# A change to a kernel

A Trainium2 kernel in Tile. Each change is traced through the code before it is run; then its result is given, and at the end why.

## The inputs

From the reference program:

~~~python
D_MODEL = 1024
BATCH = 1
SEQ = 1024
DEPTH = 1
N_MEM = 256
D_MIX = D_MODEL
ML_HEADS = 4
ML_DH = D_MIX // 2 // ML_HEADS
ML_W = ML_HEADS * ML_DH
ML_CHUNK = 64
CONV_W = 4
FX_HEADS = 8
FX_DH = (D_MIX - ML_W) // FX_HEADS
FX_W = FX_HEADS * FX_DH
Q_BLOCK = 128
X_HEADS = 4
X_DH = D_MODEL // X_HEADS
D_FF = 4 * D_MODEL
EPS = 1e-6
IN_SIZES = (2 * ML_W, ML_W, ML_W, ML_HEADS, ML_HEADS, FX_W, FX_W, FX_W, FX_HEADS)
IN_COLS = 4 * ML_W + 2 * ML_HEADS + 3 * FX_W + FX_HEADS
kernel_name = "hymba_mlstm_fox_hybrid"
_drawn_inputs = setup_inputs
def setup_inputs(seed: int = 0) -> dict:
    key = jax.random.key(seed)
    ks = jax.random.split(key, 24)
    f32 = jnp.float32
    def w(k, shape, fan_in):
        return jax.random.normal(k, shape, f32) * (fan_in ** -0.5)
    def gain(k, shape):
        return 1.0 + 0.1 * jax.random.normal(k, shape, f32)
    def small(k, shape):
        return 0.01 * jax.random.normal(k, shape, f32)
    return {
        "x": jax.random.normal(ks[0], (BATCH, SEQ, D_MODEL), f32),
        "mem": jax.random.normal(ks[1], (BATCH, N_MEM, D_MODEL), f32),
        "ln1": gain(ks[2], (DEPTH, D_MODEL)),
        "w_in": w(ks[3], (DEPTH, D_MODEL, IN_COLS), D_MODEL),
        "ml_conv_w": w(ks[4], (DEPTH, CONV_W, 2 * ML_W), CONV_W),
        "ml_conv_b": small(ks[5], (DEPTH, 2 * ML_W)),
        "ml_b_i": small(ks[6], (DEPTH, ML_HEADS)),
        "ml_b_f": 3.0 + 0.1 * jax.random.normal(ks[7], (DEPTH, ML_HEADS), f32),
        "ml_norm": gain(ks[8], (DEPTH, ML_W)),
        "fx_b_f": 3.0 + 0.1 * jax.random.normal(ks[9], (DEPTH, FX_HEADS), f32),
        "w_out": w(ks[10], (DEPTH, D_MIX, D_MODEL), D_MIX),
        "ln_x": gain(ks[11], (DEPTH, D_MODEL)),
        "ln_mem": gain(ks[12], (DEPTH, D_MODEL)),
        "w_xq": w(ks[13], (DEPTH, D_MODEL, D_MODEL), D_MODEL),
        "w_xkv": w(ks[14], (DEPTH, D_MODEL, 2 * D_MODEL), D_MODEL),
        "w_xo": w(ks[15], (DEPTH, D_MODEL, D_MODEL), D_MODEL),
        "ln2": gain(ks[16], (DEPTH, D_MODEL)),
        "w_ff1": w(ks[17], (DEPTH, D_MODEL, D_FF), D_MODEL),
        "w_ff2": w(ks[18], (DEPTH, D_FF, D_MODEL), D_FF),
        "ln_f": gain(ks[19], (D_MODEL,)),
    }
def setup_inputs(seed=0):
    import zlib
    import numpy as np
    out = dict(_drawn_inputs(seed))
    spreads = {}
    factors = {'ml_conv_b': 8.0,
     'ml_b_i': 64.0,
     'ml_b_f': 30.192,
     'fx_b_f': 31.696,
     'ln_x': 5.23,
     'ln_mem': 3.704}
    for name, (base, spread) in spreads.items():
        noise = np.random.default_rng([zlib.crc32(name.encode()), seed]).standard_normal(out[name].shape)
        drawn = base * np.exp(spread * noise) if base else spread * noise
        out[name] = __import__('jax').numpy.asarray(drawn.astype(out[name].dtype))
    for name, factor in factors.items():
        out[name] = (out[name] * factor).astype(out[name].dtype)
    return out
~~~

## The kernel

This version passes the check below. Parts that the changes do not touch are left out, as marked.

~~~python
from contextlib import ExitStack, contextmanager
import numpy as np
import concourse.bass as bass
import concourse.tile as tile
from concourse import mybir
from concourse._compat import with_exitstack
F32 = mybir.dt.float32
F32R = mybir.dt.float32r
AF = mybir.ActivationFunctionType
ALU = mybir.AluOpType
PSUM = bass.MemoryType.PSUM
DRAM = bass.MemoryType.DRAM
COMPUTE = (mybir.EngineType.PE, mybir.EngineType.Activation, mybir.EngineType.DVE, mybir.EngineType.Pool)
P = 128
T = 1024
TH = 512
D = 1024
KT = D // P
NM = 256
MLH = 4
FXH = 8
FXD = 64
XH = 4
DFF = 4096
KX = 1
CA, CB = {0: (2, 2), 1: (1, 2), 2: (1, 4)}[KX]
EPS = 1e-6
BIG = 1e30
def log1p_poly(degree=11):
    n = 400
    t = np.cos(np.pi * (np.arange(n) + 0.5) / n)
    x = (t + 1) / 2
    c = np.polynomial.chebyshev.Chebyshev.fit(x, np.log1p(x) / x, degree - 1, domain=[0, 1])
    return [float(v) for v in c.convert(kind=np.polynomial.Polynomial).coef[::-1]]
@with_exitstack
def hybrid_layer(ctx: ExitStack, tc: tile.TileContext, a: dict, out: bass.AP):
    nc = tc.nc
    v, s, g = nc.vector, nc.scalar, nc.gpsimd
    pool = ctx.enter_context(tc.tile_pool(name="sb", bufs=1))
    psum = ctx.enter_context(tc.tile_pool(name="ps", bufs=1, space=PSUM))
    dram = ctx.enter_context(tc.tile_pool(name="dr", bufs=1, space=DRAM))
    count = [0]
    def name(tag):
        count[0] += 1
        return f"{tag}_{count[0]}"
    def sb(tag, shape, bufs, dt=F32):
        return pool.tile(shape, dt, tag=tag, name=name(tag), bufs=bufs)
    def act(dt=F32R):
        return sb("act", [P, 8, TH], 7, dt)
    def quarters(dt=F32):
        t = act(dt).rearrange("p (i a) b -> p i (a b)", i=4)
        return [t[:, i] for i in range(4)]
    BUFS = dict(a=1, b=2, c=2, d=2, e=2, f=2, p=2, y=1)
    def w4(shape=(P, 1024), dt=F32):
        t = sb("w4", [P, 1024], 5, dt)[: shape[0]]
        return t.rearrange("p (a b) -> p a b", b=shape[2]) if len(shape) == 3 else t
    def z4():
        return sb("z4", [P, T + 3], 2)
# ... lines 59 to 65 stand in the diff
    def sc():
        return ps_tile("sc")
    def tp():
        return ps_tile("tp")
    def ov_():
        return ps_tile("ov")
    turn = [0]
    banks = ["mm", "tp", "m2", "tp"]
    def mm():
        tag = banks[turn[0] % len(banks)]
        turn[0] += 1
        return ps_tile(tag)
    def const(n, shape, dt=F32):
        return pool.tile(shape, dt, tag=n, name=n, bufs=1)
    load = nc.sync.dma_start
    ones = const("ones", [P, 1])
    g.memset(ones, 1.0)
    ident = const("ident", [P, P])
    g.memset(ident, 1.0)
    g.affine_select(out=ident, in_=ident, pattern=[[-1, P]], compare_op=ALU.is_equal, fill=0.0, base=0, channel_multiplier=1)
    BF16 = mybir.dt.bfloat16
    causal = const("causal", [P, TH], BF16)
    g.memset(causal, 0.0)
    g.affine_select(out=causal, in_=causal, pattern=[[-1, TH]], compare_op=ALU.is_ge, fill=-BIG, base=TH - P, channel_multiplier=1)
    half = const("half", [P, 8])
    g.memset(half, -0.5)
    vec = const("vec", [P, a["vec"].shape[1]])
    busy = ov_()
    for _ in range(15):
        nc.tensor.matmul(busy[:, :P], ident, ident, start=True, stop=True)
    def split(hi, lo, src, scale=None):
        if scale is None:
            s.activation(hi, src, AF.Copy)
            return v.tensor_tensor(out=lo, in0=src, in1=hi.bitcast(F32), op=ALU.subtract)
        else:
            s.activation(hi, src, AF.Copy, scale=scale)
            return v.scalar_tensor_tensor(out=lo, in0=src, scalar=scale, in1=hi.bitcast(F32), op0=ALU.mult, op1=ALU.subtract)
    spare = {}
    last_of = {}
    @contextmanager
    def in_order(engines=COMPUTE):
        traced = nc.cur_bb.bb.instructions
        last = traced[-1]
        yield
        start = next(k for k in reversed(range(len(traced))) if traced[k] is last) + 1
        for i in traced[start:]:
            if i.engine not in engines:
                continue
# ... lines 114 to 121 left out
    def rotate(*tags):
        spare[tags] = spare.get(tags, -1) + 1
        return w2(tags[spare[tags] % len(tags)])
    def weights(src, n=1024):
        return weight_parts(weight_load(src, n))
    def weight_load(src, n=1024):
        raw = sb("wr", [P, 1024], 2)[:, :n]
        load(raw, src)
        return raw
    def weight_parts(raw):
        n = raw.shape[1]
        hi = sb("wh", [P, 1024], 3, F32R)[:, :n]
        lo = sb("wl", [P, 1024], 3, F32R)[:, :n]
        split(hi, lo, raw)
        return hi, lo
    def mm3(ps, w, x, first, last, more=False):
        nc.tensor.matmul(ps, w[1], x[0], start=first, stop=False, skip_group_check=more)
        nc.tensor.matmul(ps, w[0], x[1], start=False, stop=False, skip_group_check=more)
        nc.tensor.matmul(ps, w[0], x[0], start=False, stop=last, skip_group_check=more)
    def both(pair, f):
        return f(pair[0]), f(pair[1])
    def rsqrt_cols(out_, sums, scale, n, over=None):
        var = col("var", n)
        if over is None:
            v.tensor_scalar(out=var, in0=sums, scalar1=scale, scalar2=EPS, op0=ALU.mult, op1=ALU.add)
        else:
            e = col("t", n)
            v.scalar_tensor_tensor(out=e, in0=over, scalar=EPS, in1=over, op0=ALU.mult, op1=ALU.mult)
            v.scalar_tensor_tensor(out=var, in0=sums, scalar=scale, in1=e, op0=ALU.mult, op1=ALU.add)
        y = col("y", n)
        g.tensor_tensor(out=y, in0=var, in1=half[:, :n], op=ALU.pow)
        t = col("t", n)
# ... lines 154 to 156 left out
    def spread(ps, cols, n):
        for t in range(n):
            nc.tensor.matmul(ps[:, t * P : (t + 1) * P], cols[:, t : t + 1].broadcast_to([P, P]), ident, start=True, stop=True)
    def sum_cols(ps, src, n):
        for t in range(n):
            nc.tensor.matmul(ps[:, t : t + 1], src[:, t * P : (t + 1) * P], ones, start=True, stop=True)
    def square_sum(acc, x, first, by=s, add=v):
        sq = acc if first else w2("c")[:, : x.shape[-1]]
        if by is s:
            s.activation(sq, x, AF.Square)
        else:
            by.tensor_tensor(out=sq, in0=x, in1=x, op=ALU.mult)
        if not first:
            add.tensor_tensor(out=acc, in0=sq, in1=acc, op=ALU.add)
    def rsqrt_sums(acc, r, nt, parts=1, bank=None, over=None):
        ps = (bank or ov_)()
        for t in range(nt):
            for e in range(parts):
                at = (e * nt + t) * P
                nc.tensor.matmul(ps[:, t : t + 1], acc[:, at : at + P], ones, start=e == 0, stop=e == parts - 1)
        rsqrt_cols(r, ps[:, :nt], 1.0 / D, nt, over)
    def rsqrt_row(acc, r, nt, parts=1, bank=None, over=None):
        rsqrt_sums(acc, r, nt, parts, bank, over)
        rb = (bank or ov_)()
        spread(rb, r, nt)
        return rb[:, : nt * P]
    rowd = dram.tile([4, T], F32, name="rowd")
    def to_row(dst, cols, n, at, bank=None):
        ps = (bank or ov_)()
        nc.tensor.transpose(ps[:n, :P], cols, ident)
        s.activation(dst[:n, :P], ps[:n, :P], AF.Copy)
        load(at.rearrange("o (t q) -> (o t) q", t=n), dst[:n, :P])
        w = min(dst.shape[1], n * P)
        return load(dst, at[:, :w].broadcast_to([P, w]))
    row = const("row", [P, T])
    rcol = const("rcol", [P, 8])
    def proj(w, x, tiles, kn=KT, order=None, into=None):
        wv = both(w, lambda t: t.rearrange("p (k c) -> p k c", k=kn))
        for half, n in order or [(hf, n) for n in range(tiles) for hf in range(2)]:
            ps = mm() if into is None else into
            for k in range(kn):
                mm3(ps, both(wv, lambda t: t[:, k, n * P : (n + 1) * P]), both(x[half], lambda t: t[:, k]), k == 0, k == kn - 1)
            yield n, half, ps
    VEC = {}
    at = 0
    for n_, w_ in (("ln1", 8), ("ln_x", 8), ("ln_mem", 8), ("ln2", 8), ("ln_f", 8), ("conv_w", 32), ("conv_b", 8), ("ml_norm", 4), ("b_i", 1), ("b_f", 1)):
        VEC[n_] = at
        at += w_
    load(vec, a["vec"])
    kxd = dram.tile([XH, P, 2, 2, NM], F32, name="kxd")
    vxd = dram.tile([XH, P, 2, 2, NM], F32, name="vxd")
    hmd = dram.tile([P, 2, KT, NM], F32, name="hmd")
    rcol_m = const("rcol_m", [P, 2])
    def mem_prepare():
        acc = w2("b")
        for i in range(KT // 2):
            raw = w2("ffde"[i])
            load(raw.rearrange("p (k c) -> p k c", k=2), a["mem"][:, 2 * i : 2 * i + 2])
            traced = len(nc.cur_bb.bb.instructions)
            square_sum(acc, raw, i == 0)
            hi = w2("p", dt=F32R)
            for e in range(2):
                c = slice(e * NM, e * NM + NM)
                gain = vec[:, VEC["ln_mem"] + 2 * i + e :][:, 0:1]
                split(hi[:, c], raw[:, c].bitcast(F32R), raw[:, c], gain)
# ... lines 222 to 229 left out
            for p_, t in enumerate((hi.bitcast(F32), raw)):
                load(hmd[:, p_, 2 * i : 2 * i + 2], t.rearrange("p (k c) -> p k c", k=2))
        rsqrt_sums(acc, rcol_m, 2, 2)
# ... lines 233 to 239 left out
    def mv_sink(t, c, ps):
        o = mv[c][:, t].rearrange("p (h e c) -> p h e c", h=2, e=2)
        split(o[:, :, 0], o[:, :, 1], ps.rearrange("p (h c) -> p h c", h=2), rcol[:, t : t + 1])
# ... lines 243 to 247 left out
    raws = [sb("wr", [P, 1024], 2) for _ in range(2)]
# ... lines 249 to 260 left out
    ws = [(sb("wh", [P, 1024], 3, F32R), sb("wl", [P, 1024], 3, F32R)) for _ in range(2)] + [(w4(dt=F32R), z4()[:, :1024].bitcast(F32R))]
    ws = [both(w, lambda z: z[:, : n * WV].rearrange("p (k c) -> p k c", k=n)) for w, n in zip(ws, (3, 3, 2))]
    tiles = [[ps_tile(t)[:, :WV] for t in ts] for ts in (("mm", "tp", "m2", "tp"), ("sc", "sc", "sc"))]
    def cut_x(hf, k):
        split(h[hf][0][:, k], h[hf][1][:, k], xs[hf][k], vec[:, VEC["ln1"] + k :][:, 0:1])
# ... lines 266 to 269 left out
    def cut_w(k):
        w = both(ws[k // 3], lambda z: z[:, k % 3, :256])
        split(*w, raws[k // 4][:, k % 4 * 256 : k % 4 * 256 + 256])
    def cut_gates(i):
        w = both(ws[i], lambda z: z[:, :, 256:])
        split(*w, wg_raw[:, 3 * i : min(3 * i + 3, KT)])
    wide = [w4() for _ in range(3)]
    pairs_ = lambda hf, k: (xa, xb)[hf][:, k - 1 : k + 1].rearrange("p a b -> p (a b)")
    def square_to(t, hf, k):
        s.activation(t, pairs_(hf, k), AF.Square)
# ... lines 280 to 282 left out
    GW = 12
    z, e, q, lf = (small[:, i:j].rearrange("p (t c) -> p t c", c=c) for i, j, c in ((0, 128, GC), (128, 224, GW), (224, 320, GW), (320, 416, GW)))
    def first_sink(hf, t):
        ps = tiles[hf][t]
# ... lines 287 to 300 left out
        cut_x(1, 0)
        add_to(wide[0], wide[2])
        cut_x(1, 1)
        add_to(wide[0], wide[1])
        for k in range(2, 6):
            cut_x(1, k)
        for k in range(KT):
            if k in (2, 3):
                cut_x(1, k + 4)
            if k == 2:
                square_to(wide[1], 1, 1)
            if k == 4:
                square_to(wide[2], 1, 3)
            first_values(1, k, range(3))
            if k == 1:
                rsqrt_sums(wide[0], rcol[:, 0:4], 4, 2)
            if 2 < k < 7:
                first_sink(0, k - 3)
            if k == 6:
                add_to(wide[1], wide[2])
                square_to(wide[0], 1, 5)
        square_to(wide[2], 1, 7)
        add_to(wide[1], wide[0])
        last_sum = add_to(wide[1], wide[2])
    tiles[1].append(ps_tile("mm")[:, :WV])
    for k in range(KT):
        first_values(1, k, (3,))
    rsqrt_sums(wide[1], rcol[:, 4:8], 4, 2)
    for t in range(4):
        first_sink(1, t)
    last_evicted = next(i for i in reversed(nc.cur_bb.bb.instructions) if i.engine == mybir.EngineType.Activation)
    def row_first():
        to_row(row, rcol, 8, rowd[0:1])
    ps = ov_()
    for to, n_, b in ((0, 4, "b_i"), (4, GW, "b_f")):
        nc.tensor.matmul(ps[:, to : to + n_], vec[:, VEC[b] : VEC[b] + 1].broadcast_to([P, P]), ident[:, 0:n_], start=True, stop=True)
    v.tensor_tensor(out=z, in0=z, in1=ps[:, :GC].rearrange("p (o c) -> p o c", o=1).broadcast_to([P, 8, GC]), op=ALU.add)
    zf = z[:, :, 4:]
    s.activation(e, zf, AF.Abs)
    s.activation(e, e, AF.Exp, scale=-1.0)
    poly = log1p_poly()
    v.tensor_scalar(out=q, in0=e, scalar1=poly[0], scalar2=poly[1], op0=ALU.mult, op1=ALU.add)
    v.tensor_tensor(out=q, in0=q, in1=e, op=ALU.mult)
    for c in poly[2:]:
        v.scalar_tensor_tensor(out=q, in0=q, scalar=c, in1=e, op0=ALU.add, op1=ALU.mult)
    v.scalar_tensor_tensor(out=lf, in0=zf, scalar=0.0, in1=q, op0=ALU.min, op1=ALU.subtract)
    steps, cum, rel, run = (t[:GW] for t in quarters())
    on = w4((GW, T))
# ... lines 349 to 355 stand in the diff
        for hf in range(2):
            ps = mm()
            for j in range(4):
                nc.tensor.transpose(ps[:GW, j * P : (j + 1) * P], lf[:, 4 * hf + j], ident)
            s.activation(steps[:, hf * TH : hf * TH + TH], ps[:GW], AF.Copy)
        for hf in range(2):
            ips.append(mm())
            for j in range(4):
                nc.tensor.transpose(ips[hf][:MLH, j * P : (j + 1) * P], z[:, 4 * hf + j, 0:MLH], ident)
        v.tensor_tensor_scan(out=cum, data0=on, data1=steps, initial=0.0, op0=ALU.mult, op1=ALU.add)
        for hf in range(2):
            c = slice(hf * TH, hf * TH + TH)
            v.tensor_tensor(out=rel[0:MLH, c], in0=ips[hf][:MLH], in1=cum[0:MLH, c], op=ALU.subtract)
        v.tensor_tensor_scan(out=run[0:MLH], data0=rel[0:MLH], data1=rel[0:MLH], initial=0.0, op0=ALU.max, op1=ALU.max)
        top = steps
        v.tensor_tensor(out=top[0:MLH], in0=cum[0:MLH], in1=run[0:MLH], op=ALU.add)
# ... lines 372 to 383 stand in the diff
            for p_ in range(2):
                load(decay[sign, p_], cut[p_].bitcast(F32))
    def token_major(w_src, sink, cs=(0, 1), between={}):
        for c in cs:
            ws = [both(weights(w_src[c, i]), lambda t: t.rearrange("p (k c) -> p k c", k=4)) for i in range(2)]
            for t in range(8):
                if t in between:
                    between[t]()
                hf, tt = divmod(t, 4)
                ps = mm()[:, 0:256]
                for k in range(KT):
                    x = both(h[hf], lambda z: z[:, k, tt * P : (tt + 1) * P])
                    mm3(ps, x, both(ws[k // 4], lambda z: z[:, k % 4]), k == 0, k == KT - 1)
                sink(t, c, ps)
    def conv_silu(n, hi, lo):
        w = weights(a["w_in"][n])
        z = z4()
        g.memset(z[:, 0:3], 0.0)
        for _, hf, ps in proj(w, h, 1):
            v.tensor_tensor(out=z[:, 3 + hf * TH : 3 + hf * TH + TH], in0=ps, in1=row[:, hf * TH : hf * TH + TH], op=ALU.mult)
        y = z4()[:, :T]
        cw = VEC["conv_w"] + 4 * n
        v.tensor_scalar(out=y, in0=z[:, 0:T], scalar1=vec[:, cw : cw + 1], scalar2=vec[:, VEC["conv_b"] + n : VEC["conv_b"] + n + 1], op0=ALU.mult, op1=ALU.add)
        for j in range(1, 4):
            v.scalar_tensor_tensor(out=y, in0=z[:, j : j + T], scalar=vec[:, cw + j : cw + j + 1], in1=y, op0=ALU.mult, op1=ALU.add)
        t = z[:, 0:T]
        s.activation(t, y, AF.Tanh, scale=0.5)
        v.scalar_tensor_tensor(out=y, in0=t, scalar=1.0, in1=y, op0=ALU.add, op1=ALU.mult)
        split(hi, lo, y, 0.5)
# ... lines 413 to 447 stand in the diff
    def carry(hd, q, y, m1, c, n_):
        e = w2("c")
        load(e, rows[hd : hd + 1, TH:].broadcast_to([P, TH]))
        s.activation(e, e, AF.Exp, bias=m1)
        ps = mm()
        mm3(ps, c, both(q, lambda t: t[:, TH:]), True, True)
        num, den = w2("f"), w2("b")
        v.tensor_tensor(out=num, in0=ps, in1=e, op=ALU.mult)
        v.scalar_tensor_tensor(out=den, in0=y[:, TH:], scalar=n_, in1=e, op0=ALU.mult, op1=ALU.mult)
# ... lines 457 to 467 stand in the diff
            num = ov_()
            acc = den1 if hf else w2("b")
            last = 4 * hf + 3
            for j in range(4 * hf, last + 1):
                d0 = j - 4 * hf
                c0 = min(d0 * P, 256)
                sp = sc()
                ks = both(k, lambda z: z[:, j * P : (j + 1) * P])
                mm3(sp[:, c0:], ks, both(q, lambda z: z[:, hf * TH + c0 : hf * TH + TH]), True, True)
                wt = acc if j == 0 else w2("c")
                s.activation(wt[:, c0:], nmb[:, c0:], AF.Exp, bias=gcol[:, j, hd : hd + 1])
                n_ = d0 * P + P - c0
                g.affine_select(out=wt[:, c0 : c0 + n_], in_=wt[:, c0 : c0 + n_], pattern=[[1, n_]], compare_op=ALU.is_ge, fill=0.0, base=c0 - d0 * P, channel_multiplier=-1)
                v.scalar_tensor_tensor(out=wt[:, c0:], in0=sp[:, c0:], scalar=float(P) ** -0.5, in1=wt[:, c0:], op0=ALU.mult, op1=ALU.mult)
                wh, wl = w2("d", dt=F32R), w2("e", dt=F32R)
                split(wh[:, c0:], wl[:, c0:], wt[:, c0:])
                if j:
# ... lines 485 to 520 stand in the diff
            v.scalar_tensor_tensor(out=y, in0=og[:, hf * TH : hf * TH + TH], scalar=1.0, in1=y, op0=ALU.add, op1=ALU.mult)
            yh, yl = w2("y", dt=F32R), y.bitcast(F32R)
            split(yh, yl, y, 0.5)
            load(mix[hf, 0, :, hd], yh.bitcast(F32))
            load(mix[hf, 1, :, hd], yl.bitcast(F32))
    fqk = dram.tile([2, 2, 4, P, T], F32, name="fqk")
    def fx_project(which, n):
        w = weights(a["w_in"][12 + 4 * which + n])
        for _, hf, ps in proj(w, h, 1):
            lo = w2("p")
            v.scalar_tensor_tensor(out=lo, in0=ps, scalar=1.0 if which else FXD ** -0.5, in1=row[:, hf * TH : hf * TH + TH], op0=ALU.mult, op1=ALU.mult)
            hi = w2("p", dt=F32R)
            split(hi, lo.bitcast(F32R), lo)
            load(fqk[which, 0, n, :, hf * TH : hf * TH + TH], hi.bitcast(F32))
            load(fqk[which, 1, n, :, hf * TH : hf * TH + TH], lo)
    fvd = dram.tile([FXH, P, 8, 2 * FXD], F32, name="fvd")
    def fv_sink(t, c, ps):
        o = rotate("b", "p", "c").bitcast(F32R).rearrange("p (h e c) -> p h e c", h=4, e=2)
        split(o[:, :, 0], o[:, :, 1], ps.rearrange("p (h c) -> p h c", h=4), rcol[:, t : t + 1])
        load(fvd[4 * c : 4 * c + 4, :, t].rearrange("h p c -> p h c"), o.bitcast(F32).rearrange("p h e c -> p h (e c)"))
    closing = iter(())
    def ml_project(hd):
        qk = quarters(F32R) if hd % 2 else [w4(dt=F32R) for _ in range(4)]
        q, k = qk[:2], qk[2:]
        yk = conv_silu(MLH + hd, *k)
        next(closing, None)
        fx_project(0, hd)
        next(closing, None)
        state = carried(hd, yk)
        next(closing, None)
        yq = conv_silu(hd, *q)
        fx_project(1, hd)
        sums = carry(hd, q, yq, *state)
        og = w4()
        for _, hf, ps in proj(weights(a["w_in"][8 + hd]), h, 1):
            o = og[:, hf * TH : hf * TH + TH]
            v.tensor_tensor(out=o, in0=ps, in1=row[:, hf * TH : hf * TH + TH], op=ALU.mult)
            s.activation(o, o, AF.Tanh, scale=0.5)
        return q, k, og, *sums
    banks[:] = ["tp", "m2", "tp", "sc", "mm", "sc", "sc"]
    turn[0] = 0
    token_major(a["w_mv"], mv_sink, (1,), {2: row_first, 4: gate_rows})
    gate_cols()
    banks[:] = ["mm", "tp", "m2", "tp"]
    with tc.issue_after(last_sum.ins):
        mem_prepare()
    ready = ml_project(0)
    for hd in range(MLH):
        closing = ml_head(hd, *ready)
        next(closing)
        if hd < MLH - 1:
            ready = ml_project(hd + 1)
    row_m = row[:, :NM]
    to_row(row_m, rcol_m, 2, rowd[1:2, :NM])
# ... lines 575 to 582 left out
    def fx_load(hd):
# ... lines 584 to 589 left out
        for at_, i, sign in ((0, 2, 0), (32, 3, 1)):
            coming.append((hs[at_ : at_ + 2, i], decay[sign, :, MLH + hd, :]))
    def fx_step():
        if coming:
            dst, src = coming.pop(0)
            load(dst.bitcast(F32), src)
    class Tile:
        def __init__(self, hd, i, pt):
            self.hd, self.i, self.pt = hd, i, pt
            self.wid = (i + 1) * P
            self.parts = [(c0, min(c0 + TH, self.wid)) for c0 in range(0, self.wid, TH)]
            self.mxs, self.dens = col("mx", 2), col("den", 2)
            self.ps = []
        def score(self, e):
            qs, kh, qs2, kl = (stacks[self.hd % 2][:, i] for i in range(4))
            it = slice(self.i * P, self.wid)
            c0, c1 = self.parts[e]
            c2 = max(c1, c0 + 256)
            sp = sc()
            nc.tensor.matmul(sp[:, : c2 - c0], qs2[:, it], kl[:, c0:c2], start=True, stop=False)
            nc.tensor.matmul(sp[:, : c2 - c0], qs[:, it], kh[:, c0:c2], start=False, stop=True)
            self.ps.append(sp[:, : c1 - c0])
        def top(self, e):
            ps = self.ps[e]
            if e + 1 < len(self.parts):
                v.tensor_reduce(out=self.mxs[:, e : e + 1], in_=ps, axis=mybir.AxisListType.X, op=ALU.max, negate=True)
            else:
                v.tensor_tensor_reduce(
# ... lines 618 to 620 left out
                    scale=-1.0,
# ... lines 622 to 624 left out
                    accum_out=self.mxs[:, e : e + 1],
                )
        def exp(self, e):
            s.activation(self.pt[:, slice(*self.parts[e])], self.ps[e], AF.Exp, bias=self.mxs[:, e : e + 1], scale=1.0 if e + 1 < len(self.parts) else -1.0, accum_out=self.dens[:, e : e + 1])
            if e:
                s.activation(self.mxs[:, 0:1], self.mxs[:, 0:1], AF.Exp, bias=self.mxs[:, 1:2], scale=-1.0)
        def scale(self):
            den = self.dens[:, 0:1]
            if len(self.parts) > 1:
                v.scalar_tensor_tensor(out=den, in0=den, scalar=self.mxs[:, 0:1], in1=self.dens[:, 1:2], op0=ALU.mult, op1=ALU.add)
            v.reciprocal(den, den)
            for e, c in enumerate(self.parts):
                x = self.pt[:, slice(*c)]
                g.tensor_scalar(out=x, in0=x, scalar1=den, scalar2=self.mxs[:, 0:1] if e + 1 < len(self.parts) else 1.0, op0=ALU.mult, op1=ALU.mult)
    cut_turn = [0]
    class Values:
# ... lines 641 to 644 left out
        def turn(self):
            self.ps = tp()
            for d in range(self.d0, 4):
                nc.tensor.transpose(self.ps[:, d * P : (d + 1) * P], self.pts[d][:, self.j * P : (self.j + 1) * P], ident)
        def cut(self):
            c = slice(self.d0 * P, TH)
            cut_turn[0] += 1
            if cut_turn[0] % 3:
                self.p = w2("d", dt=F32R), w2("e", dt=F32R)
# ... lines 654 to 660 left out
            split(ph[:, c], pl[:, c], self.ps[:, c])
        def add(self):
            c0 = min(self.d0 * P, 256)
            for t in self.p[::-1]:
                nc.tensor.matmul(self.ov[:, c0:], self.fv[:, self.j], t[:, c0:], start=self.j == 0 and t is self.p[1], stop=self.last and t is self.p[0])
    om = {}
    def fx_close(hd, hf, ov):
        if hd % 2 == 0:
            om[hf] = w2("f")
        rng = slice(hd % 2 * FXD, hd % 2 * FXD + FXD)
        t = w2("c")
        s.activation(t[0:FXD], ov[FXD:], AF.Copy)
        v.tensor_tensor(out=om[hf][rng], in0=ov[0:FXD], in1=t[0:FXD], op=ALU.add)
    def fx_store(hd, hf):
        if hd == FXH - 1:
            t = w4(dt=F32R)
            mix_fx[hf].append((t[:, :TH], t[:, TH:]))
            split(*mix_fx[hf][-1], om[hf])
            return
        hi, lo = w2("y", dt=F32R), om[hf].bitcast(F32R)
        split(hi, lo, om[hf])
        def store():
            load(mix[hf, 0, :, MLH + hd // 2], hi.bitcast(F32))
            load(mix[hf, 1, :, MLH + hd // 2], lo.bitcast(F32))
        late.append(store)
    rooms = {}
    def score_parts():
        for hd in range(FXH):
            for hf in range(2):
# ... lines 690 to 695 left out
                for d in range(4):
                    x = Tile(hd, 4 * hf + d, rooms[hd, hf][d])
                    for e in range(len(x.parts)):
                        yield x, e
# ... lines 700 to 705 left out
    def value_steps():
        fvs = {0: fv_load(0)}
        for hd in range(FXH):
            if hd == FXH - 1:
                mix_fx_in()
            for hf in range(2):
                ov = ov_()
                for j in range(4 * hf + 4):
                    yield Values(hd, hf, j, rooms[hd, hf], fvs[hd], ov)
# ... lines 715 to 718 left out
    x1d = dram.tile([2, P, KT, TH], F32, name="x1d")
# ... lines 720 to 723 left out
    def key_unit(n):
        def run(ws):
            w = both(ws[0], lambda t: t.rearrange("p (k c) -> p k c", k=KT))
            ps = mm()
            for k in range(KT):
                mm3(ps[:, :NM], both(w, lambda t: t[:, k]), (hm[:, 0, k], hm[:, 1, k]), k == 0, k == KT - 1)
                yield 1.5, k == KT - 1, lambda: sink(ps)
        def sink(ps):
            t = rotate(*ROOM).rearrange("p (e c) -> p e c", e=2)
            v.tensor_tensor(out=t[:, 1], in0=ps[:, :NM], in1=row_m, op=ALU.mult)
            def store():
                split(t[:, 0].bitcast(F32R), t[:, 1].bitcast(F32R), t[:, 1])
# ... lines 736 to 738 left out
    def value_unit(hd):
        def run(ws):
            ws = [both(w, lambda t: t.rearrange("p (k c) -> p k c", k=4)) for w in ws]
            for t in range(2):
                ps = mm()[:, :NM]
                for k in range(KT):
                    x = (hm[:, 0, k, t * P : (t + 1) * P], hm[:, 1, k, t * P : (t + 1) * P])
                    mm3(ps, x, both(ws[k // 4], lambda z: z[:, k % 4]), k == 0, k == KT - 1)
                    yield 1.5, k == KT - 1, lambda: sink(t, ps)
        def sink(t, ps):
            o = rotate(*ROOM).bitcast(F32R).rearrange("p (e c) -> p e c", e=2)
            split(o[:, 0], o[:, 1], ps, rcol_m[:, t : t + 1])
# ... lines 751 to 753 left out
    def mix_in(hf):
        t = act().rearrange("p (e k) c -> p e k c", e=2)
        mixes[hf] = [(t[:, 0, k], t[:, 1, k]) for k in range(MLH)]
        for _ in range(KX):
            z = z4()[:, :T].bitcast(F32R).rearrange("p (e c) -> p e c", e=2)
            mixes[hf].append((z[:, 0], z[:, 1]))
        pieces.extend((mixes[hf][k][p_], mix[hf, p_, :, k]) for k in range(MLH + KX) for p_ in range(2))
    mix_fx = []
    def mix_fx_in():
        t = act().rearrange("p (h e k) c -> p h e k c", h=2, e=2)
        mix_fx.extend([(t[:, hf, 0, k], t[:, hf, 1, k]) for k in range(2)] for hf in range(2))
        pieces.extend((mix_fx[hf][k][p_], mix[hf, p_, :, MLH + KX + k]) for hf in range(2) for k in range(2) for p_ in range(2))
    def mix_step():
        if pieces:
            dst, src = pieces.pop(0)
            load(dst.bitcast(F32), src)
# ... lines 770 to 772 left out
    def out_unit(hf, n):
        def run(ws):
# ... lines 775 to 781 left out
            w = both(ws[0], lambda t: t.rearrange("p (k c) -> p k c", k=MLH + KX))
            ps = mm()
            for k in range(MLH + KX):
                mm3(ps, both(w, lambda t: t[:, k]), mixes[hf][k], k == 0, k == MLH + KX - 1)
                yield 3.0, k == MLH + KX - 1, lambda: sink(x, ps)
# ... lines 787 to 794 left out
    sources = [(u, src) for u, (srcs, _) in enumerate(units) for src in srcs]
    raws_, ages, cuts_, halves, last_raw = [], [], {}, [0], []
    now = [0, 0, False]
    def raw_load():
        n = len(raws_)
        if n < len(sources):
            src = sources[n][1]
            raw = sb("wr", [P, 1024], 2)[:, : src.shape[-1]]
            last_raw[:] = [load(raw, src)]
            raws_.append(raw)
            ages.append(now[1])
    def cut_half():
# ... lines 807 to 809 left out
        if e == 0:
            cuts_.setdefault(sources[n][0], []).append(tuple(sb(t, [P, 1024], 3, F32R)[:, :c] for t in ("wh", "wl")))
        hi, lo = cuts_[sources[n][0]][-1]
        c = slice(e * c // 2, (e + 1) * c // 2)
        s.activation(hi[:, c], raw[:, c], AF.Copy)
# ... lines 815 to 827 left out
    def filler():
        for u, (srcs, run) in enumerate(units):
# ... lines 830 to 834 left out
            while not now[2] and halves[0] < 2 * sum(w_ <= u for w_, _ in sources):
                yield None
            cut_for(u)
            yield from run(cuts_.pop(u))
    parts, steps_, fill = score_parts(), value_steps(), filler()
# ... lines 840 to 843 left out
    def slot(values, until):
        with in_order((*COMPUTE, mybir.EngineType.SP) if values or until else COMPUTE):
# ... lines 846 to 859 left out
            tops = scored[:]
            scored.clear()
            for t, e in tops:
                t.top(e)
# ... lines 864 to 871 left out
            topped[:] = tops
            for t, e in exps:
                t.exp(e)
            while exped:
                exped.pop(0).scale()
            exped.extend(t for t, e in exps if e == len(t.parts) - 1)
            fx_step()
            mix_step()
            part = next(parts, None)
# ... lines 881 to 888 left out
            while spent[0] < until:
                step = next(fill, None)
                if step is None:
# ... lines 892 to 931 left out
    x1_accs = [w2("b"), w2("b")]
    mix_done = []
    def full_sink(n, hf, ps):
# ... lines 935 to 940 left out
        split(hi[:, n], lo[:, n], t, vec[:, VEC["ln_x"] + n :][:, 0:1])
# ... lines 942 to 944 left out
    def row_second(hf):
        rsqrt_sums(x1_accs[hf], rcol[:, 4 * hf : 4 * hf + 4], 4)
        if hf:
            to_row(row, rcol, 8, rowd[2:3])
    for n0 in (0, 4):
        ws = [weights(a["w_out_b"][n0 // 2 + i], 6 * P) for i in range(2)]
        for hf in range(2):
# ... lines 952 to 961 left out
    def cross_head(hd, hf, oh, ol):
        q = []
        for kk in range(2):
            t = [rotate(*tags).bitcast(F32R) for tags in ((("b",), ("c",)), (("p",), ("a", "y")))[kk]]
            for _, _, ps in proj(weights(a["w_xq"][2 * hd + kk]), h2, 1, order=[(hf, 0)], into=ps_tile(("mm", "m2")[kk])):
                split(*t, ps, 1.0 / 16.0)
# ... lines 968 to 974 left out
        pts = [(w2("d", dt=F32R), w2("e", dt=F32R)) for _ in range(2)]
        pr = z4()[:, :T].rearrange("p (i c) -> p i c", i=4)
        den, rden, mxc = col("den", 4), col("rden", 4), col("mx", 4)
        sps = [sc().rearrange("p (i c) -> p i c", i=2) for _ in range(2)]
# ... lines 979 to 985 left out
        for i in range(4):
            s.activation(pr[:, i], sps[i // 2][:, i % 2], AF.Exp, bias=mxc[:, i : i + 1], scale=rcol[:, 4 * hf + i : 4 * hf + i + 1], accum_out=den[:, i : i + 1])
# ... lines 988 to 990 left out
        yield
        for m in range(2):
            ps = tp()
            for i in range(4):
                nc.tensor.transpose(ps[:, i * P : (i + 1) * P], pr[:, i, m * P : (m + 1) * P], ident)
            split(*pts[m], ps)
        for kk in range(2):
            n = 2 * hd + kk
            ov = ov_()
            for m in range(2):
                mm3(ov, both(vx_parts, lambda z: z[:, m, kk * P : (kk + 1) * P]), pts[m], m == 0, m == 1)
            split(oh[:, n], ol[:, n], ov)
    x2d = dram.tile([P, KT // 2, 2, 2, TH], F32, name="x2d")
    ys, free = [[], []], []
    def y_next(hf):
        if not free:
# ... lines 1007 to 1010 left out
            else:
                free.append(w2("def"[(n - 10) % 3]))
        ys[hf].append(free.pop(0))
    NB = 8
    ORDER = ("11", "t1", "t3", "t2", "21", "t4", "22")
    right = [dram.tile([7, P, 2, 2, TH], F32, name=f"right{b}") for b in range(NB - 1)]
    plain = dram.tile([4, P, 2, 2, TH], F32, name="plain")
    cycle = ("sc", "mm", "tp", "sc", "m2", "tp", "sc", "ov")
# ... lines 1019 to 1027 left out
    def raw_pair(p_, n0, n1):
        raws = [sb("wr", [P, 1024], 2) if p_ % 2 else z4()[:, :1024] for _ in range(2)]
# ... lines 1030 to 1034 left out
    def left_up(p_, group):
# ... lines 1036 to 1039 left out
        hi, lo = (sb(t, [P, 1024], 3, F32R) for t in ("wh", "wl"))
        split(hi, lo, (r1, r2, r1)[group])
        if group == 0:
            h22, l22 = (w2(t, dt=F32R) for t in ("bc" if p_ else "ay"))
            split(h22, l22, x22)
# ... lines 1045 to 1065 left out
    for at, (p_, i) in enumerate(jobs):
        if i in GROUP:
            first.setdefault((p_, GROUP[i]), at)
    prep = sorted(first, key=first.get)
    LEAD = 5
    def prepare(at):
        while prep and first[prep[0]] <= at + LEAD:
            left_up(*prep.pop(0))
    def cut_h(c, hf, ks=range(4)):
        k0 = 4 if c in ("21", "22", "t4") else 0
        for k in ks:
            ins = split(H[c][0][:, k], H[c][1][:, k], ys[hf][k0 + k])
        return ins
    accs = [w2("b") for _ in range(2)]
    inv = gcol.rearrange("p a b -> p (a b)")[:, :8]
    def xo_sink(n, hf, ps):
        t = rotate("p", "y", "a") if hf == 0 else w2("p")
# ... lines 1083 to 1088 left out
    def norm_factors(hf):
        ps = bank()
        sum_cols(ps[:, 0:4], accs[hf], 4)
# ... lines 1092 to 1096 left out
        for _, _, ps in proj(weights(a["w_xo"][n]), os_, 1, order=[(0, 0)]):
# ... lines 1098 to 1103 left out
    for hf in range(2):
        oh, ol = act(), act()
        for hd in range(XH):
            steps = cross_head(hd, hf, oh, ol)
            next(steps)
# ... lines 1109 to 1111 left out
            for _ in steps:
# ... lines 1113 to 1125 left out
        for _, _, ps in proj(w, os_, 1, order=[(1, 0)]):
# ... lines 1127 to 1131 left out
    parts = [[ys[hf][4 * i + k] for k in range(4)] for i in range(2) for hf in range(2)]
    def third(k):
        y12, y22 = parts[1][k], parts[3][k]
        sub(y12, y22, y12)
        cut_h("t3", 1, (k,))
    def fourth(k):
        y11, y21 = parts[0][k], parts[2][k]
# ... lines 1139 to 1141 left out
    def squared(x, y):
        s.activation(x, y, AF.Relu)
        s.activation(x, x, AF.Square)
    class Pair:
# ... lines 1146 to 1150 left out
        def run(self, i, l):
# ... lines 1152 to 1159 left out
            if i == 1:
                self.p1 = w2("p") if 1 < self.p_ < NP - 2 else row[:, TH * (self.p_ % 2) :][:, :TH]
                s.activation(self.p1, ps, AF.Copy)
            elif i == 2:
                u["11"] = rotate("a", "y") if self.p_ > 1 else w2("p")
# ... lines 1165 to 1169 left out
            elif i in (6, 3):
                if "12" not in u:
                    u["12"] = w2("f")
# ... lines 1173 to 1183 left out
    def put(dst, x):
        hi = rotate("d", "e").bitcast(F32R)
        split(hi, x.bitcast(F32R), x)
        load(dst[0], hi.bitcast(F32))
        load(dst[1], x)
    def put_right(b, k, pair):
# ... lines 1190 to 1196 left out
        def two():
# ... lines 1198 to 1205 left out
        return [one, two, lambda: put(to("t3"), u12), four, lambda: put(to("21"), u21), lambda: put(to("t2"), t[2]), lambda: put(to("t4"), t[4])]
# ... lines 1207 to 1209 left out
    after = [None]
    def left(src):
        q = sb("wr", [P, 1024], 2)
        after[0] = load(q, src)
# ... lines 1214 to 1220 left out
        split(hq, lq, q[:, 1:])
        hs, ls = (sb(t, [P, 1024], 3, F32R).rearrange("p (q c) -> p q c", q=4) for t in ("wh", "wl"))
        split(hs, ls, sums)
# ... lines 1224 to 1228 left out
    for at, (p_, i) in enumerate(jobs):
        prepare(at)
        for _ in range(2 if at < 2 else 1):
            if rest and at:
                rest.pop(0)()
        if at == 6:
            norm_factors(1)
        if at == 30:
            to_row(by_norms, inv, 8, rowd[3:4], bank)
        if at == len(jobs) - 3:
# ... lines 1239 to 1248 left out
    def rights(b, at):
        t = act()
        n = min(2, 7 - at)
        for e in range(n):
            load(t[:, 4 * e : 4 * e + 4].bitcast(F32), right[b][at + e].rearrange("p e k c -> p (e k) c"))
        return {SEVEN[at + e]: (t[:, 4 * e : 4 * e + 2], t[:, 4 * e + 2 : 4 * e + 4]) for e in range(n)}
# ... lines 1255 to 1260 left out
    def residual(m, at):
        i, hf = ((1, 1), (0, 1), (1, 0), (0, 0))[at]
        t = w2("b" if at == 0 else "c")
# ... lines 1264 to 1266 left out
        if at == 0:
            kept[m] = t
        elif at < 3:
# ... lines 1270 to 1272 left out
    steps = [(b, m) for b in range(NB - 1) for m in range(4)]
# ... lines 1274 to 1280 left out
        for i, hf in ((0, 1), (1, 0)):
            g.tensor_tensor(out=x[:, i, hf], in0=x[:, i, hf], in1=x[:, 1, 1], op=ALU.add)
    for at, (b, m) in enumerate(steps):
# ... lines 1284 to 1286 left out
        if at + 1 < len(steps):
            b1, m1 = steps[at + 1]
            lefts = left(a["w_ff2q"][b1, m1])
# ... lines 1290 to 1298 left out
        for i, of, y, op in ((1, 1, x22, ALU.add), (5, 5, x22, ALU.add), (7, 7, x22, ALU.add), (6, 6, x22, ALU.add), (2, 1, x11, ALU.add), (4, 5, x21, ALU.subtract), (3, 7, x12, ALU.subtract)):
# ... lines 1300 to 1306 left out
            if b == 0 and i in (1, 2, 4, 3):
                s.activation(y, ps, AF.Copy, scale=1.0 if op is ALU.add else -1.0)
# ... lines 1309 to 1319 left out
    def last_weights(i):
# ... lines 1321 to 1323 left out
        else:
            w[i] = w4(dt=F32R), w4(dt=F32R)
            split(*w[i], raw)
        w[i] = both(w[i], lambda t: t.rearrange("p (k c) -> p k c", k=4))
    def finish(acc, hf, c0, wid, parts):
        n = wid // P
        r, var, e, y_, t = (col(c, n) for c in ("r", "var", "den", "y", "t"))
        over = inv[:, 4 * hf + c0 // P :][:, :n]
        v.scalar_tensor_tensor(out=e, in0=over, scalar=EPS, in1=over, op0=ALU.mult, op1=ALU.mult)
        ps = bank()
        for i in range(n):
            for k in range(parts):
                nc.tensor.matmul(ps[:, i : i + 1], acc[:, k * wid + i * P :][:, :P], ones, start=k == 0, stop=k == parts - 1)
        v.scalar_tensor_tensor(out=var, in0=ps[:, :n], scalar=1.0 / D, in1=e, op0=ALU.mult, op1=ALU.add)
        g.tensor_tensor(out=y_, in0=var, in1=half[:, :n], op=ALU.pow)
        yield
# ... lines 1340 to 1342 left out
        yield
        rb = bank()[:, :wid]
        spread(rb, r, n)
        rb = rb.rearrange("p (o c) -> p o c", o=1).broadcast_to([P, 2, wid])
        yield
        for k in range(0, KT, 2):
            y = x2[k // 4][:, k // 2 % 2, :, hf, c0 : c0 + wid]
            v.tensor_tensor(out=y, in0=y, in1=rb, op=ALU.mult)
            load(out[:, k : k + 2, hf * TH + c0 : hf * TH + c0 + wid], y)
            yield
    def last_part(hf, c0, c1, ending):
        wid = c1 - c0
        parts = 1 if wid == TH else 2
        acc = w2("b")
        for n in range(KT):
# ... lines 1358 to 1360 left out
            for k in range(4):
                mm3(ps, both(w[n // 2], lambda t: t[:, k, (n % 2) * P : (n % 2 + 1) * P]), both(us[k], lambda t: t[:, hf * TH + c0 : hf * TH + c1]), k == 0, k == 3)
            y = x2[n // 4][:, n // 2 % 2, n % 2, hf, c0:c1]
            v.tensor_tensor(out=y, in0=ps, in1=y, op=ALU.add)
            if n == KT - 1 and parts == 2:
                s.activation(acc[:, wid:], y, AF.Square)
            else:
                square_sum(acc[:, :wid], y, n == 0, add=v if parts == 1 else g)
            s.activation(y, y, AF.Copy, scale=vec[:, VEC["ln_f"] + n :][:, 0:1])
            if n:
                next(ending, None)
        return finish(acc, hf, c0, wid, parts)
    ending = last_part(0, 0, TH, iter(()))
    with in_order():
        for c0 in (0, 256):
            ending = last_part(1, c0, c0 + 256, ending)
        for _ in ending:
            pass
def _layout(i):
    f = lambda n: np.asarray(i[n])
    fm = lambda x: np.ascontiguousarray(x.T.reshape(8, 128, -1).transpose(1, 0, 2))
    vc = lambda x: x.reshape(-1, 128).T
# ... lines 1383 to 1396 left out
    return {
# ... lines 1398 to 1404 left out
        "w_out_a": stat(f("w_out")[0][: 128 * (MLH + KX)], 128 * CA),
        "w_out_b": stat(f("w_out")[0][128 * (MLH + KX) :], 128 * CB),
# ... lines 1407 to 1414 left out
def kernel(**inputs):
# ... lines 1416 to 1420 left out
    out = nc.dram_tensor("out", [P, KT, T], F32, kind="ExternalOutput").ap()
# ... lines 1422 to 1425 left out
    return np.ascontiguousarray(y.transpose(2, 1, 0)).reshape(1, T, D)
~~~

## The check

Each version is built for the chip and then run in the instruction-level simulator with its race detector on. The run must end, and the outputs must be finite and agree with the reference within bounds. A version can fail by a data race, a semaphore race, a deadlock, NaN or inf, wrong values, a read of memory that it has not written, or a refusal by the build. The simulator fills memory that was never written with NaN and refuses most reads of bytes that still belong to an earlier tile. Tile gives a tile its slot at its first write; tiles of one tag take their slots in the order in which the code first writes them, while other ready work may be reordered; a deadlock over slots is found when the kernel is built.

## Change 1, to the kernel above

~~~diff
--- before.py
+++ after.py
@@ -59,7 +59,7 @@
     def w2(tag, n=512, dt=F32, p=P):
         return sb("r_" + tag, [P, 512], BUFS[tag], dt)[:p, :n]
     def col(tag, n=1, bufs=3):
-        return sb("c_" + tag, [P, 8], bufs)[:, :n]
+        return sb("c_" + tag, [P, max(n, 8)], bufs)[:, :n]
     PBUFS = dict(sc=3, mm=1, m2=1, tp=2, ov=1)
     def ps_tile(tag):
         return psum.tile([P, 512], F32, tag=tag, name=name(tag), bufs=PBUFS[tag])
@@ -349,7 +349,10 @@
     g.memset(on, 1.0)
     rows = dram.tile([MLH, T], F32, name="rows")
     gcol = const("gcol", [P, 8, MLH])
-    emc = const("emc", [P, 8, MLH])
+    emc = const("emc", [P, MLH, 8])
+    rels = dram.tile([MLH, TH], F32, name="rels")
+    tops = dram.tile([MLH, T], F32, name="tops")
+    along = lambda x: x.rearrange("h (p i) -> p h i", i=8)
     decay = dram.tile([2, 2, GW, T], F32, name="decay")
     def gate_rows():
         ips = []
@@ -372,12 +375,16 @@
         neg = on
         v.tensor_scalar(out=neg[0:MLH], in0=run[0:MLH], scalar1=-1.0, scalar2=None, op0=ALU.mult)
         load(rows, neg[0:MLH])
+        load(rels, rel[0:MLH, :TH])
+        load(tops, top[0:MLH])
+        load(emc, along(tops))
     def gate_cols():
-        for dst, src in ((gcol, rel), (emc, steps)):
-            tps = ov_()
-            for j in range(8):
-                nc.tensor.transpose(tps[:, j * MLH : (j + 1) * MLH], src[0:MLH, j * P : (j + 1) * P], ident[:MLH, :MLH])
-            s.activation(dst.rearrange("p a b -> p (a b)"), tps[:, : 8 * MLH], AF.Copy if dst is gcol else AF.Exp, scale=1.0 if dst is gcol else -1.0)
+        tps = ov_()
+        for j in range(8):
+            nc.tensor.transpose(tps[:, j * MLH : (j + 1) * MLH], rel[0:MLH, j * P : (j + 1) * P], ident[:MLH, :MLH])
+        s.activation(gcol.rearrange("p a b -> p (a b)"), tps[:, : 8 * MLH], AF.Copy)
+        flat = emc.rearrange("p a b -> p (a b)")
+        s.activation(flat, flat, AF.Exp, scale=-1.0)
         cut = (w4(dt=F32R)[:GW], w4(dt=F32R)[:GW])
         for sign in range(2):
             split(cut[0], cut[1], cum, 1.0 - 2.0 * sign)
@@ -413,35 +420,28 @@
         return y
     def carried(hd, y):
         cols = col("m", 8, 1)
-        m0, m1, n_, wc = (cols[:, i:j] for i, j in ((0, 1), (1, 2), (2, 3), (4, 8)))
+        m0, m1, n_ = (cols[:, i : i + 1] for i in range(3))
         load(m0, rows[hd : hd + 1, TH - 1 : TH].broadcast_to([P, 1]))
-        s.activation(wc, gcol[:, 0:4, hd], AF.Exp, bias=m0)
-        v.tensor_scalar(out=wc, in0=wc, scalar1=0.5 * float(P) ** -0.5, scalar2=None, op0=ALU.mult)
+        yw = w2("c")
+        load(yw, rels[hd : hd + 1].broadcast_to([P, TH]))
+        s.activation(yw, yw, AF.Exp, bias=m0)
+        v.tensor_tensor_reduce(out=yw, in0=y[:, :TH], in1=yw, scale=0.5 * float(P) ** -0.5, scalar=0.0, op0=ALU.mult, op1=ALU.add, accum_out=n_)
         kt = mm() if hd else sc()
         turn[0] += hd == 0
         for j in range(4):
-            nc.tensor.transpose(kt[:, j * P : (j + 1) * P], y[:, j * P : (j + 1) * P], ident)
-        kw = w2("c")
-        v.tensor_tensor(
-            out=kw.rearrange("p (j c) -> p j c", j=4),
-            in0=kt.rearrange("p (j c) -> p j c", j=4),
-            in1=wc.rearrange("p (j o) -> p j o", o=1).broadcast_to([P, 4, P]),
-            op=ALU.mult,
-        )
+            nc.tensor.transpose(kt[:, j * P : (j + 1) * P], yw[:, j * P : (j + 1) * P], ident)
         kh, kl = w2("d", dt=F32R), w2("e", dt=F32R)
-        split(kh, kl, kw)
+        split(kh, kl, kt)
         ps = mm()
         for j in range(4):
             for t in (kl, kh):
                 nc.tensor.matmul(ps[:, 0:256], t[:, j * P : (j + 1) * P], mv_of(hd, j), start=j == 0 and t is kl, stop=j == 3 and t is kh)
-        for j in range(4):
-            nc.tensor.matmul(ps[:, 256:257], kw[:, j * P : (j + 1) * P], ones, start=j == 0, stop=j == 3, skip_group_check=True)
         c32 = w2("c", P)
         s.activation(c32, ps[:, P : 2 * P], AF.Copy)
         v.tensor_tensor(out=c32, in0=ps[:, 0:P], in1=c32, op=ALU.add)
         c2 = w2("p", 2 * P, F32R)
         hi, lo = c2[:, 0:P], c2[:, P:]
-        v.tensor_scalar(out=n_, in0=ps[:, 256:257], scalar1=0.5, scalar2=None, op0=ALU.mult)
+        v.tensor_scalar(out=n_, in0=n_, scalar1=0.5, scalar2=None, op0=ALU.mult)
         v.tensor_scalar(out=m1, in0=m0, scalar1=-1.0, scalar2=None, op0=ALU.mult)
         split(hi, lo, c32)
         return m1, (hi, lo), n_
@@ -457,11 +457,13 @@
         return num, den
     mix = dram.tile([2, 2, P, KT, TH], F32, name="mix")
     facd = dram.tile([MLH, T], F32, name="facd")
+    sumd = dram.tile([MLH, 2, T], F32, name="sumd")
+    pick = const("pick", [P, 4], F32R)
+    for c0, c1, x in ((0, 1, 1.0), (1, 3, 0.0), (3, 4, 1.0)):
+        g.memset(pick[:, c0:c1].bitcast(F32), x)
     def ml_head(hd, q, k, og, num1, den1):
         fac = col("fac", 8)
         nums = []
-        dens = col("dens", 8)
-        sqs = col("sqs", 8)
         for hf in range(2):
             nmb = w2("a")
             load(nmb, rows[hd : hd + 1, hf * TH : hf * TH + TH].broadcast_to([P, TH]))
@@ -485,36 +487,44 @@
                     g.tensor_tensor(out=acc[:, c0:], in0=wt[:, c0:], in1=acc[:, c0:], op=ALU.add)
                 vj = mv_of(hd, j)
                 mm3(num[:, c0:], (vj[:, :P], vj[:, P:]), (wh[:, c0:], wl[:, c0:]), d0 == 0, j == last)
-            sq = w2("c")
+            sh, sl = w2("d", dt=F32R), w2("e", dt=F32R)
+            split(sh, sl, acc)
             if hf:
                 nsb = num1
                 v.tensor_tensor(out=nsb, in0=num, in1=nsb, op=ALU.add)
-                s.activation(sq, nsb, AF.Square)
+                src = nsb
             else:
                 nsb = w2("f")
                 s.activation(nsb, num, AF.Copy)
-                s.activation(sq, num, AF.Square)
-            ps = sc()
-            sum_cols(ps[:, 0:4], acc, 4)
-            sum_cols(ps[:, 4:8], sq, 4)
-            s.activation(dens[:, 4 * hf : 4 * hf + 4], ps[:, 0:4], AF.Abs)
-            v.tensor_copy(sqs[:, 4 * hf : 4 * hf + 4], ps[:, 4:8])
+                src = num
+            sq, qh, ql = w2("c"), w2("d", dt=F32R), w2("e", dt=F32R)
+            s.activation(sq, src, AF.Square)
+            split(qh, ql, sq)
+            ps = sc()[:2]
+            for e, parts in enumerate(((sl, sh), (ql, qh))):
+                for x in parts:
+                    nc.tensor.matmul(ps, pick[:, 2 * e : 2 * e + 2], x, start=x is sl, stop=x is qh)
+            two = w2("y", p=2)
+            s.activation(two, ps, AF.Copy)
+            load(sumd[hd, :, hf * TH : hf * TH + TH], two)
             nums.append(nsb)
-        v.tensor_tensor(out=dens, in0=dens, in1=emc[:, :, hd], op=ALU.max)
+        both_ = col("dens", 16).rearrange("p (e i) -> p e i", e=2)
+        load(both_, along(sumd[hd]))
+        dens, sqs = both_[:, 0], both_[:, 1]
+        yield
+        s.activation(dens, dens, AF.Abs)
+        v.tensor_tensor(out=dens, in0=dens, in1=emc[:, hd], op=ALU.max)
         rd = col("rd", 8)
         v.reciprocal(rd, dens)
         v.tensor_tensor(out=sqs, in0=sqs, in1=rd, op=ALU.mult)
         v.tensor_tensor(out=sqs, in0=sqs, in1=rd, op=ALU.mult)
         rsqrt_cols(fac, sqs, 1.0 / P, 8)
         v.tensor_tensor(out=fac, in0=fac, in1=rd, op=ALU.mult)
-        yield
+        at = facd[hd : hd + 1]
+        load(along(at)[:, 0], fac)
         for hf in range(2):
             fb = w2("a")
-            at = facd[hd : hd + 1]
-            if hf == 0:
-                to_row(fb, fac, 8, at, sc)
-            else:
-                load(fb, at[:, TH:].broadcast_to([P, TH]))
+            load(fb, at[:, hf * TH : hf * TH + TH].broadcast_to([P, TH]))
             yield
             y = nums[hf]
             v.scalar_tensor_tensor(out=y, in0=y, scalar=vec[:, VEC["ml_norm"] + hd : VEC["ml_norm"] + hd + 1], in1=fb, op0=ALU.mult, op1=ALU.mult)
~~~

### Trace

**1. Hunks in order.**
- `col`: shape becomes `[P, max(n, 8)]`, tags `c_*`, bufs 3.
- Gates: `emc` becomes `[P, MLH, 8]`. New DRAM tiles `rels [4,512]` and `tops [4,1024]`. New view `along`.
- `gate_rows`: three more DMAs. `gate_cols`: one `ov` bank instead of two, and Exp in place on `emc`.
- `carried`: weighting before the transpose. `yw` on `r_c`, `n_` from `accum_out`, the `wc`/`kw` block and the column-256 matmuls removed.
- Before `ml_head`: DRAM `sumd [4,2,1024]`, const `pick [P,4]` F32R.
- `ml_head`: sums through two-column matmuls on `sc`, evicted through `r_y`, stored in `sumd`, reloaded as `c_dens` [P,2,8]. The yield moves and the `facd` write changes.

**2. `col` and space.** All printed columns have n at most 8, so only `col("dens", 16)` grows: 64 bytes a slot, 192 for three. Tag `c_sqs` (three slots of 32 bytes) disappears. `pick` adds 32 bytes a partition. Growth is small. `c_dens` is a different tag from `c_den`, so its larger shape meets no other shape.

**3. Does `emc` agree in token order with its consumer?** `along` is `"h (p i) -> p h i", i=8`: 1024 = 128 × 8, token 8p + i. Partition 0 holds tokens 0..7, partition 64 holds 512..519, partition 127 holds 1016..1023. `load(emc, along(tops))` moves `[128,4,8]` into `[128,4,8]`, in contiguous runs of 8. The consumer reads `emc[:, hd]`, `[P,8]`, against `both_[:, 0]`, loaded by the same `along` from `sumd[hd]`, `[2,1024]` to `[128,2,8]`. Both carry token 8p + i. `gcol` keeps j·128 + p and is used per key block `gcol[:, j, hd]`, so the two orders never meet.

**4. Who writes `tops`, `rels` and `emc` before they are read?** `top = steps`, and `v.tensor_tensor(out=top[0:MLH] ...)` writes all 1024 columns before `load(tops, top[0:MLH])`. `rel[0:MLH]` is written in both halves before `load(rels, rel[0:MLH, :TH])`. DRAM pool tiles get tracked dependencies, so `load(emc, along(tops))` waits for the store rather than trusting queue order; the Trainium skill's DMA page says two DMAs on one queue are not ordered without a completion wait. `s.activation(flat, flat, AF.Exp, scale=-1.0)` follows the load of all 32 columns. The name `tops` is rebound only inside `slot`, a local there. `gate_rows` is called before `gate_cols`, and both precede `ml_project(0)`.

**5. Does `yw` give the same weighted keys?** Old: `kw[t, c] = y[c, t] · exp(rel[t] + m0) · 0.5·P^-0.5`, tokens on partitions. New: `yw` is `rels[hd]` broadcast to `[P,512]`, then Exp with bias `m0`, then multiplied by `y[:, :TH]` with the scale, all feature-major. Four transposes of 128 columns give the same layout as the old `kw`. `m0` is `rows[hd, 511]`, which is `-run[511]`. `run` is a cumulative maximum that includes position 511, so every exponent for t at most 511 is not above zero and nothing overflows.

**6. Does `accum_out` include the scale?** In `Tile.top` the same instruction uses `scale=-1.0`, and `exp` then uses `mxs` as bias with scale -1.0, which is consistent only when the accumulator holds the reduction of the scaled values. So `n_` is the sum over 512 tokens of `yw`, the old matmul with `ones`. The later `in0=n_, scalar1=0.5` keeps the old factor. `out=yw` with `in1=yw` uses identical access patterns; both inputs are SBUF from partition 0, so the two-quadrant hazard does not arise. `n_` is column 2 of `cols`, apart from `m0` at 0 and `m1` at 1.

**7. `split(kh, kl, kt)`.** ACT reads PSUM `kt`; then DVE takes `in0=kt` from PSUM and `in1=hi` from SBUF. That is one PSUM tensor input, within the limit that the Trainium skill's PSUM page gives VectorE. The two reads of one bank are ordered through `hi`. `turn` steps as before: one `mm()` (or `sc()` plus one) and one more `mm()`. Dropping columns 256:257 takes their only reader with it.

**8. Slots in `carried`.** `r_c` has two: `yw`, then `c32`. `yw` is finished after the transposes, and `c32` needs their product. No cycle.

**9. The two-row sums.** `pick`: column 0 is 1, columns 1 and 2 are 0, column 3 is 1. For e=0, `pick[:, 0:2]` is (1,0); for e=1, `pick[:, 2:4]` is (0,1). Matmul order: `sl` with start, `sh`, `ql`, `qh` with stop. All four write the same `[2,512]`, so one start opens the bank and the rest add: row 0 is sum(acc), row 1 is sum(sq). Width 512 is one bank. Both operands are F32R, and hi plus lo keeps almost all fp32 bits.

**10. Is `pick` legal as F32R when memset through a F32 view?** 0.0 and 1.0 are exact in any reduced format. The passing code feeds F32R operands written through `.bitcast(F32)` by DMA. Whether the builder objects to a GpSimd memset through such a view is not shown, and the Trainium skill does not say. This stays a small open risk. The three memsets cover all four columns.

**11. Are `acc` and `sq` whole before `split`?** hf=0: `wt = acc if j == 0` with c0=0 writes 512 columns; j=1 adds from 128, j=2 and j=3 from 256. hf=1: j runs 4..7 on `den1`, already fully written by `carry`. `sq` is written across 512 from `num` or `nsb`. `sh` and `qh` take `r_d` slots after the loop's `wh`; each waits only for earlier matmuls. `sl`, `ql` likewise on `r_e`.

**12. `two` and the reload.** `w2("y", p=2)` is `[2,512]`; ACT copies PSUM `[2,512]`; the DMA fills `sumd[hd, :, 0:512]`, then `512:1024`. `load(both_, along(sumd[hd]))` covers both stores and waits for both. `r_y` has one slot: `two` of hf 0, `two` of hf 1, then `yh` in the closing part; each releases on its DMA, and none depends on a later one.

**13. Yields.** Previously: one after `fac`, one per hf. Now: one after the reload, one per hf. `ml_project` still calls `next(closing, None)` three times before `carry` takes its `r_f` slots, so `nums` are released in code order. Finishing head 3 lies in lines left out; the yield count is unchanged.

**14. `facd`.** `along(at)[:, 0]` is `[128,8]`, writing `fac[p,i]` to token 8p + i. Both `fb` loads read rows in natural token order after that write, on the single `r_a` slot, one after another. `rsqrt_cols` receives `[P,8]` views and `half[:, :8]`. The loop variables `c0, c1, x` rebind outer names that the printed closures shadow locally.

**15. Weighing.** No fault follows from the printed lines. The riskiest new access is the `sumd` round trip, closed by tracked DRAM dependencies and by the same `along` view for `emc`, `both_` and `facd`. The remaining doubt is the builder's view of `pick` as an F32R operand. The forecast is a pass.

Verdict before the run: it passes the check (chance of passing: 83 in 100).

### Result

The version passed the check. It also gave the right result on a Trainium2 chip.

## Why change 1 passed

A near version produced NaN or inf:

~~~text
NonfiniteError: c_y_197_1487 has 54 nan elements, 5.2734375%
~~~

From that version to this one:

~~~diff
--- before.py
+++ after.py
@@ -460,5 +460,6 @@
     sumd = dram.tile([MLH, 2, T], F32, name="sumd")
     pick = const("pick", [P, 4], F32R)
-    v.tensor_copy(pick, ident[:, 0:1].broadcast_to([P, 4]))
+    for c0, c1, x in ((0, 1, 1.0), (1, 3, 0.0), (3, 4, 1.0)):
+        g.memset(pick[:, c0:c1].bitcast(F32), x)
     def ml_head(hd, q, k, og, num1, den1):
         fac = col("fac", 8)
~~~

The easiest place to break was the pair of rows that `nc.tensor.matmul(ps, pick[:, 2 * e : 2 * e + 2], x, ...)` adds into one bank. `pick` must hold (1,0) and (0,1) on all 128 partitions. The loop `((0, 1, 1.0), (1, 3, 0.0), (3, 4, 1.0))` writes that: row 0 becomes the sum of `acc`, row 1 the sum of `sq`, which is a sum of squares.

The near version used `v.tensor_copy(pick, ident[:, 0:1].broadcast_to([P, 4]))`. Column 0 of `ident` is 1 on partition 0 and 0 elsewhere, so all four columns select only partition 0, and both rows receive `acc[0] + sq[0]`. That can be negative. `dens` passes through `AF.Abs`, but `sqs` does not; scaled by `rd` twice, it gives a negative `var`, and `g.tensor_tensor(out=y, in0=var, ... op=ALU.pow)` with -0.5 gives NaN.

The message fits: `c_y` is the tag of that `y`, and 54 of 128 × 8 = 1024 elements is 5.2734375%. It names no call site, so `rsqrt_cols` in `ml_head` is the likely one. The rule comes from the code's arithmetic. The new-order loads agree because `emc`, `both_` and `facd` all use `along`.

The trace in hindsight. The forecast was right. Step 9 decided it: columns (1,0) and (0,1) put the two sums in separate rows. Step 2 is loose: `"grows: 64 bytes a slot, 192 for three"` gives the new size; the growth is 32 bytes a slot, 96 for three, and the removed `c_sqs` gives back the same 96. The yields recount correctly: three before, three after. Step 10's doubt is settled: the build accepted the memset through `pick[:, c0:c1].bitcast(F32)`. Step 13 rested on left-out lines for the last head. Step 15 ranked the `sumd` round trip as riskiest; the near run shows that the contents of `pick` were at least as delicate, though step 9 had closed them.

To carry over. When column sums move from separate matmuls to one accumulating matmul with a selector operand, check the selector's value on every partition and in every column. Then check whether a row that feeds a negative power can go below zero if rows mix.
